# A change to a kernel

A Trainium2 kernel in raw Bass. Each change is traced through the code before it is run; then its result is given, and at the end why.

## The inputs

From the reference program:

~~~python
D_MODEL = 1024
BATCH = 1
SEQ = 256
DEPTH = 1
N_HEADS_ATTN = 8
HEAD_DIM = 64
ATTN_WIDTH = N_HEADS_ATTN * HEAD_DIM
IDX_HEADS = 8
IDX_DIM = 32
TOPK_MAX = 256
Q_BLOCK = 128
CONV_WIDTH = D_MODEL - ATTN_WIDTH
CONV_GROUPS = 8
CONV_K = 3
MIX_WIDTH = ATTN_WIDTH + CONV_WIDTH
ROPE_THETA = 500000.0
ROPE_DIM = HEAD_DIM // 4
D_FF = ((-(-8 * D_MODEL // 3)) + 255) // 256 * 256
DEEPNORM_ALPHA = (2.0 * DEPTH) ** 0.25
DEEPNORM_BETA = (8.0 * DEPTH) ** -0.25
EPS = 1e-5
NEG_INF = -1e30
IN_SPLITS = (ATTN_WIDTH, HEAD_DIM, HEAD_DIM, IDX_HEADS * IDX_DIM, IDX_DIM, IDX_HEADS,
             CONV_WIDTH, CONV_WIDTH, CONV_WIDTH)
IN_COLS = sum(IN_SPLITS)
DEPTH_2 = 2
N_MIXERS = 4
N_PER_MIXER = tuple((DEPTH_2 - m + N_MIXERS - 1) // N_MIXERS for m in range(N_MIXERS))
PLE_DIM = 256
ROPE_THETA_2 = 10000.0
EPS_2 = 1e-6
D_FF_2 = (-((-8 * D_MODEL) // 3) + 255) // 256 * 256
GLA_HEADS = 4
GLA_DK = D_MODEL // 2
GLA_DV = D_MODEL
GLA_HK = GLA_DK // GLA_HEADS
def setup_inputs(seed=0):
    out = dict(first_inputs(seed))
    for name, value in second_inputs(seed + 1).items():
        if name != "x":
            out[name + "_2"] = value
    return out
def setup_inputs(seed=0):
    import zlib
    import numpy as np
    out = dict(_drawn_inputs(seed))
    spreads = {}
    factors = {'ple_norm_2': 5.684,
     'gla_b_gate_f_2': 8.0,
     'gla_b_gate_b_2': 8.0,
     'diff_g_q_2': 3.644,
     'diff_g_k_2': 3.703,
     'diff_lam_q1_2': 2.864,
     'diff_lam_k1_2': 5.567,
     'diff_lam_k2_2': 6.176,
     'diff_g_sub_2': 2.796}
    for name, (base, spread) in spreads.items():
        noise = np.random.default_rng([zlib.crc32(name.encode()), seed]).standard_normal(out[name].shape)
        drawn = base * np.exp(spread * noise) if base else spread * noise
        out[name] = jnp.asarray(drawn.astype(out[name].dtype))
    for name, factor in factors.items():
        out[name] = (out[name] * factor).astype(out[name].dtype)
    return out
~~~

## The kernel

This version passes the check below. Parts that the changes do not touch are left out, as marked.

~~~python
from contextlib import ExitStack
import numpy as np
import concourse.bass as bass
from concourse import mybir
F32 = mybir.dt.float32
F32R = mybir.dt.float32r
ALU = mybir.AluOpType
ACT = mybir.ActivationFunctionType
AX = mybir.AxisListType.X
P = 128
T = 256
D = 1024
KT = D // P
# ... lines 14 to 21 left out
EPS1, EPS2 = 1e-5, 1e-6
GH, GDK, GDV = 4, 128, 256
# ... lines 24 to 38 left out
    at, n = {}, 0
    for name, k in rows:
        at[name] = n
# ... lines 42 to 76 left out
    def __init__(self, name, n, cols, tiles, dmas, by="split", loop=False, ahead=True, ring=True,
                 slot=None):
        self.name, self.n, self.cols, self.tiles, self.dmas = name, n, cols, tiles, dmas
# ... lines 80 to 119 left out
        ph.next = next((q for q in phases[n + 1:] if q.split), None) if ph.ahead else None
# ... lines 121 to 123 left out
class At:
# ... lines 125 to 132 left out
    def lin(self, base, per):
        return base + self.i * per if self.it is None else self.it * (2 * per) + (base + (1 + self.b) * per)
# ... lines 135 to 146 left out
def wait(eng, sem, value):
    if not isinstance(value, int) or value > 0:
        eng.wait_ge(sem, value)
class Steps:
    def __init__(self, eng, own):
        self.eng, self.own, self.n = eng, own, {}
    def seen(self, sem, k=1):
        self.n[sem.name] = self.n.get(sem.name, 0) + k
    def next(self, sem, k=1):
        self.seen(sem, k)
        self.eng.wait_ge(sem, self.n[sem.name])
    def again(self, sem=None, less=0):
        sem = sem or self.own
        wait(self.eng, sem, self.n.get(sem.name, 0) - less)
    def did(self, ins, sem=None):
        sem = sem or self.own
        self.seen(sem)
        ins.then_inc(sem, 1)
    def link(self, ins, sem=None):
        self.did(ins, sem)
        self.again(sem)
class Banks:
# ... lines 169 to 173 left out
    def claim(self, b, sem):
        self.settle(b)
        self.n[sem.name] = self.n.get(sem.name, 0) + 1
        self.last[b.name] = (sem, self.n[sem.name])
        return self.n[sem.name]
# ... lines 179 to 181 left out
def build(nc, a, out):
    ctx = ExitStack()
    with ctx:
# ... lines 185 to 188 left out
        place = {}
        def sb(name, words, dt=F32, at=None):
            o = taken[0] if at is None else at
            if at is None:
                taken[0] += (words + 7) // 8 * 8
            assert o + words <= ARENA, (name, o + words)
            place[name] = o
            return nc.alloc_sbuf_tensor_at(name, [P, words], dt, offset=BASE + 4 * o)
# ... lines 197 to 200 left out
        ones = sb("ones", P)
# ... lines 202 to 215 left out
        res = sb("res", KT * T)
# ... lines 217 to 219 left out
        mean = sb("mean", T)
        sq_sum = sb("sq_sum", T)
        rstd = sb("rstd", T + 2)
        work = sb("work", 2048)
        acthi, actlo = sb("acthi", FT * T, F32R), sb("actlo", FT * T, F32R)
        U = place["acthi"]
        xin, pin = sb("xin", 2048, at=place["work"]), sb("pin", 1024, at=U + 9600)
# ... lines 227 to 232 stand in the diff
        upad = sb("upad", 4 * (T + 2), at=U + 5376)
        conv = sb("conv", 4 * T, at=U + 6408)
        mixed = sb("mixed", KT * T, at=U + 7432)
        relu = sb("relu", 2 * 384, at=U + 9480)
        score, kept = sb("score", 384, at=U + 10248), sb("kept", 384, at=U + 10632)
        mix_sq = sb("mix_sq", KT * T, at=U)
        W = place["work"]
# ... lines 240 to 246 left out
        xlo = sb("xlo", KT * T, F32R, at=place["om"])
# ... lines 248 to 256 left out
        g_sq = sb("g_sq", 2048, at=place["olo"])
        g_rs = sb("g_rs", 1024, at=U + 8192)
        O = place["om"]
# ... lines 260 to 262 left out
        g_z = sb("g_z", T, at=place["mean"])
# ... lines 264 to 269 left out
        o_tok = sb("o_tok", 2048, at=O)
        G = [ctx.enter_context(nc.psum_tensor(f"gemm{i}", [P, 512], F32)) for i in range(4)]
        X = [ctx.enter_context(nc.psum_tensor(f"aux{i}", [P, 512], F32)) for i in range(4)]
        def sem(name):
            return ctx.enter_context(nc.semaphore(name))
        landed = [sem("landed0"), sem("landed1")]
        side_in = sem("side_in")
        late_scaled, sq_added = sem("late_scaled"), sem("sq_added")
        res_in, mod_set = sem("res_in"), sem("mod_set")
        c_in, early_in = sem("c_in"), [sem("early_in0"), sem("early_in1")]
        params_in, gates_in, const_in, x_in = sem("params_in"), sem("gates_in"), sem("const_in"), sem("x_in")
        set_zero = sem("set_zero")
        hi_ready, lo_ready = sem("hi_ready"), sem("lo_ready")
        scaled_by_c, pool_summed, dve_summed = sem("scaled_by_c"), sem("pool_summed"), sem("dve_summed")
        z_done = sem("z_done")
        tile_done = sem("tile_done")
        dve_read = sem("dve_read")
        act_step, dve_step, pool_step = sem("act_step"), sem("dve_step"), sem("pool_step")
        setup_t, c_ready_t, c_ready, p_in = sem("setup_t"), sem("c_ready_t"), sem("c_ready"), sem("p_in")
        lam_sum, lam_exp = sem("lam_sum"), sem("lam_exp")
# ... lines 290 to 297 stand in the diff
            sem("v_src"), sem("gc_ready"), sem("idx_done"), sem("relu_done"), sem("idx_acc"))
        mixed_ready, mod_done, mod_read = sem("mixed_ready"), sem("mod_done"), sem("mod_read")
        score_done, score_read, max_ready, exp_done, prob_ready = (
            sem("score_done"), sem("score_read"), sem("max_ready"), sem("exp_done"), sem("prob_ready"))
        trans_done, pt_ready, pv_done, pv_read = sem("trans_done"), sem("pt_ready"), sem("pv_done"), sem("pv_read")
# ... lines 303 to 326 left out
        def tl(buf, t, n=1, w=T):
            if isinstance(t, int):
                return buf[:, t * w:(t + n) * w]
            return buf[:, bass.ds(t * w, n * w)]
        def bc(ap, n):
            w = ap.shape[1]
            return ap.rearrange("p (r n) -> p r n", r=1).to_broadcast([P, n, w])
        def v3(ap, n):
            return ap.rearrange("p (r n) -> p r n", r=n)
# ... lines 336 to 357 left out
        def down(w):
# ... lines 359 to 373 left out
        sources = {
# ... lines 375 to 377 left out
            "out0": columns(a["w_out"][0], 0),
            "gate_up0": gate_up(a["w_gate"][0], 0, a["w_up"][0], 0), "down0": down(a["w_down"][0]),
            "gla_z": z_slab,
# ... lines 381 to 385 left out
        for k in (1, 2):
            f_in, w_p = a["ffn_w_in_2"][k - 1], a["ple_w_proj_2"][k - 1]
            sources[f"gate_up{k}"] = gate_up(f_in, 0, f_in, F)
            sources[f"down{k}"] = down(a["ffn_w_out_2"][k - 1])
            sources[f"ple_proj{k}"] = lambda i, slot, w_p=w_p: [(flat(slot, 2, D), kmaj(w_p, 0, D))]
            sources[f"ple_gate{k}"] = columns(a["ple_w_gate_2"][k - 1], 0)
        def bank_of(ph, at, t):
            if ph.tiles == 2:
                return (G[t], 72) if ph.name == "in_v" else (G[2 * at.parity + t], 512)
            if ph.tiles == 8:
                return (G + X[1:])[t % 7], T
            return G[at.parity if ph.tiles == 1 else t], T
        def quarters(ph, t):
            early = {1: (4,), 2: (2, 2), 4: (1, 1, 1, 1) if ph.name[:3] == "in_" else (2, 2, 0, 0), 8: (4,) + 7 * (0,)}
            each = early[ph.tiles]
            return range(sum(each[:t]), sum(each[:t + 1]))
        def follow(ph, at):
            if at.it is not None:
                return ph, At(at.i + 1, at.it, at.b + 1)
# ... lines 405 to 410 stand in the diff
        def _(sp):
            sp.dma_start(rows_c[0:KT, :], a["c"][0].rearrange("(r n) -> r n", n=P)).then_inc(c_in, 16)
            sp.dma_start(ident, a["shape_constants"][:, 0:P]).then_inc(c_in, 16)
            for ph in PHASES:
                if ph.by == "pool":
                    continue
                if not ph.ring:
# ... lines 418 to 420 left out
                    for dst, src in sources[ph.name](0, early[i]):
                        sp.dma_start(dst, src).then_inc(early_in[i], 16)
                    if i == 1:
                        sp.dma_start(v3(xin[:, :], 2), a["x"][0].rearrange("(t p) n -> p t n", p=P)).then_inc(x_in, 16)
# ... lines 425 to 435 left out
            for tt in range(TT):
                sp.wait_ge(out_read, 2 * (tt + 1))
                sp.dma_start(out[0, tt * P:(tt + 1) * P, :], tl(o_tok, tt, w=D)).then_inc(stored, 16)
            sp.wait_ge(stored, 16 * TT)
        @block.gpsimd
        def _(pool):
            me = Steps(pool, pool_step)
            me.did(pool.memset(ones[:, :], 1.0), set_zero)
            me.did(pool.memset(eps[:, 0:1], EPS1), set_zero)
            me.did(pool.memset(eps[:, 1:2], EPS2), set_zero)
            def rope_cosines(r):
                src, tiles, cos = ((2, (0, 1), "cos_q"), (4, (2, 3), "cos_q"), (8, (4, 7), None), (8, (5, 6), "cos_i"))[r]
# ... lines 448 to 450 left out
                if cos:
                    me.did(pool.tensor_tensor(v3(tl(rope_out, tiles[0], 2), 2), v3(tl(rope_in, tiles[0], 2), 2),
                                              bc(C(cos, T), 2), ALU.mult), rope_cos)
# ... lines 454 to 458 left out
            for t in range(KT):
                me.did(pool.tensor_scalar(tl(om, t), tl(res, t), mod[:, 8 + t:9 + t], mod[:, t:t + 1],
                                          ALU.mult, ALU.add), om_ready)
# ... lines 462 to 464 left out
            def sum_slab(i):
# ... lines 466 to 468 left out
                me.link(pool.tensor_tensor(w[:, 0:2048], w[:, 0:2048], w[:, 2048:4096], ALU.add))
                me.link(pool.tensor_tensor(w[:, 0:1024], w[:, 0:1024], w[:, 1024:2048], ALU.add))
                wait(pool, mod_done, half_free(i))
                pool.wait_ge(olo_ready, KT)
                me.did(pool.tensor_tensor(tl(macc, mod_half(i), w=512), w[:, 0:512], w[:, 512:1024], ALU.add), pool_summed)
# ... lines 474 to 486 left out
            def ffn(k):
                ph = PH[f"gate_up{k}"]
                n0 = FT * k
                def body(at):
                    for j in range(2):
                        n = at.lin(n0 + j, 2)
                        t = at.lin(j, 2)
                        wait(pool, silu_done, n + 1)
                        wait(pool, up_in, n + 1)
                        wait(pool, actlo_ready, n - 1)
                        pool.tensor_tensor(tl(prod, j), tl(sg, j), tl(ut, j), ALU.mult).then_inc(prod_done, 1)
                        if not (isinstance(t, int) and t == 0):
                            wait(pool, acthi_ready, n)
                            pool.tensor_tensor(tl(actlo, t - 1), tl(prod, 1 - j), tl(acthi, t - 1).bitcast(F32),
                                               ALU.subtract).then_inc(actlo_ready, 1)
                rounds(pool, ph, body)
# ... lines 503 to 509 stand in the diff
                me.next(sq_ready, 2)
                me.did(pool.tensor_tensor(sq_sum[:, :], tl(sq, 0), tl(sq, 1), ALU.add))
                for t in range(2, KT):
                    me.next(sq_ready)
                    me.again()
                    ins = pool.tensor_tensor(sq_sum[:, :], sq_sum[:, :], tl(sq, t), ALU.add)
                    me.did(ins) if t < KT - 1 else me.did(ins, squares_summed)
            def add_square(m, a0, slots, parity, n=None):
                wait(pool, sq_added, m + a0)
                src = tl(slots, parity)
                if isinstance(m, int) and m == 0:
                    pool.tensor_copy(sq_sum[:, :], src).then_inc(sq_added, 1)
                else:
                    last = isinstance(m, int) and m == KT - 1
                    pool.tensor_tensor(sq_sum[:, :], sq_sum[:, :], src, ALU.add).then_inc(
                        squares_summed if last else sq_added, 1)
            def sum_squares_early(name):
                n, a0, ph = me.n.get(sq_ready.name, 0), me.n.get(sq_added.name, 0), PH[name]
                def body(at):
                    for t in range(ph.tiles):
                        m = at.lin(t, ph.tiles)
                        pool.wait_ge(sq_ready, m + (n + 1))
                        add_square(m, a0, dsq, t % 2 if ph.tiles > 1 else at.parity)
                rounds(pool, ph, body)
                me.seen(sq_ready, KT)
                me.seen(sq_added, KT - 1)
                me.seen(squares_summed)
            def ple(k):
                a0 = me.n.get(sq_added.name, 0)
                for t in range(KT):
# ... lines 540 to 545 left out
                    if k == 1:
                        for m in {KT - 1: (t - 2, t - 1, t)}.get(t, (t - 2,) if t >= 2 else ()):
                            me.next(sq_ready)
                            add_square(m, a0, gsq, m % 2)
                if k == 1:
                    me.seen(sq_added, KT - 1)
                    me.seen(squares_summed)
            def late_tiles(n):
                pool.wait_ge(sd_ready, (5, 6)[n])
                for t in (4, 6):
                    me.did(pool.tensor_tensor(v3(tl(res, t, 2), 2), v3(tl(res, t, 2), 2), bc(rstd[:, 0:T], 2),
                                              ALU.mult), late_scaled)
            late_tiles(0)
            ffn(0)
            late_tiles(1)
            skip_squares("gla_z")
            sum_squares()
            pool.wait_ge(z_ready, 1)
            for d in range(2):
                me.link(pool.memset(seg[d][:, :], 1.0))
                edge = 0 if d == 0 else CH - 1
                me.did(pool.memset(v3(seg[d][:, :], 16)[:, :, edge:edge + 1], 0.0), seg_ready)
# ... lines 568 to 570 left out
            for h in range(GH):
# ... lines 572 to 574 left out
            skip_squares("gate_up1")
# ... lines 576 to 579 left out
            for r in range(8):
# ... lines 581 to 584 left out
                me.did(pool.tensor_tensor(v3(d_t1[:, :], 2), v3(tl(buf, t, 2), 2), bc(C("cos_d", T), 2),
                                          ALU.mult), qk_cos)
            skip_squares("gate_up2")
# ... lines 588 to 592 left out
        def _(act):
# ... lines 594 to 609 left out
            for n, bank in enumerate((X[0], X[1], X[2], G[1])):
                me.next(setup_t)
                me.did(act.activation(tl(res, n, w=512), bank[:, :], ACT.Copy), res_in)
# ... lines 613 to 623 left out
            def ahead(ph, at, q):
# ... lines 625 to 627 left out
                if q == 0:
                    wait(act, tile_done, at.lin(ph.tile0, ph.tiles))
                split(*nxt, q)
            def high_and_square(m, o, a0, src, hi, slots, parity):
                wait(act, om_ready, m + (o + 1))
                act.activation(tl(hi, m), src, ACT.Copy).then_inc(ohi_ready, 1)
                wait(act, sq_added, m + (a0 - 1))
                act.activation(tl(slots, parity), tl(res, m), ACT.Square).then_inc(sq_ready, 1)
            def next_seen():
                for sem_ in (om_ready, ohi_ready, sq_ready):
                    me.seen(sem_, KT)
                me.seen(sq_added, KT - 1)
            def prep(order=range(KT), free=None, squares=False, then=None, hi=ohi):
                if free:
                    wait(act, tile_done, free)
                for t in order:
# ... lines 644 to 647 left out
                    if squares:
                        me.did(act.activation(tl(sq, t), tl(res, t), ACT.Square), sq_ready)
            def root(bank, n, scale, e, dst, done=stat_done, ready=sd_ready):
                me.next(done)
                me.link(act.activation(dst, bank[:, 0:n], ACT.Ln, bias=eps[:, e:e + 1], scale=scale))
                me.did(act.activation(dst, dst, ACT.Exp, scale=-0.5), ready)
            def roots(pairs, scale, e, done=stat_done, ready=sd_ready):
                for bank, dst in pairs:
                    me.next(done)
                    me.did(act.activation(dst, bank[:, :], ACT.Ln, bias=eps[:, e:e + 1], scale=scale))
                me.again()
                for bank, dst in pairs:
                    me.did(act.activation(dst, dst, ACT.Exp, scale=-0.5), ready)
            def squares(groups, src, buf):
                for g in groups:
                    me.next(mixed_ready, 2)
                    me.did(act.activation(tl(buf, 2 * g, 2), tl(src, 2 * g, 2), ACT.Square), sq_ready)
            def group_root(groups, src, buf, scale, e, banks, then=None):
# ... lines 666 to 668 left out
                roots([(banks[n], tl(buf, 2 * g, 2)) for n, g in enumerate(groups)], scale, e)
            act.wait_ge(set_zero, 3)
            for q in range(4):
                split(PH["in_q"], At(0), q)
            act.wait_ge(mod_set, 1)
            me.again(res_in)
            for t in range(KT):
# ... lines 676 to 681 stand in the diff
                    bank, n = bank_of(ph, at, t)
                    kw = {"scale": scale_of(t)} if scale_of else {}
                    me.did(act.activation(dst_of(at, t), bank[:, 0:n], ACT.Copy, **kw), sem_)
                return one
            def gemm(name, one=None, after=None):
                ph = PH[name]
                def body(at):
                    for t in range(ph.tiles):
                        for q in quarters(ph, t):
                            ahead(ph, at, q)
                        if one:
                            one(ph, at, t)
                        if after:
                            after(at, t)
                rounds(act, ph, body)
            def scale_by_c(i):
                ph = PH[f"ada{i}"]
                act.wait_ge(side_in, 16 * (POOL_SLABS.index(i) + 1))
                for k in range(KT):
                    w = raw[ph.slot][:, 512 * k:512 * (k + 1)]
                    ins = act.activation(w, w, ACT.Copy, scale=c_act[:, k:k + 1])
# ... lines 703 to 705 left out
            me.did(act.activation(lam[:, 2:4], lam[:, 0:2], ACT.Exp), lam_exp)
# ... lines 707 to 720 left out
            for i in range(NH + 1):
                if i < NH:
                    me.next(max_ready)
                    for qt, (c0, n) in enumerate(((0, P), (P, 2 * P))):
                        ap = logit[:, 384 * (i % 2) + c0:384 * (i % 2) + c0 + n]
                        ins = act.activation(ap, ap, ACT.Exp, bias=neg_max[:, 2 * (i % 2) + qt:2 * (i % 2) + qt + 1],
# ... lines 727 to 735 left out
                    if i >= 3:
                        act.wait_ge(pv_done, i - 2)
                    me.did(act.activation(tl(prob_t, (i - 1) % 2, w=384), G[2 + (i - 1) % 2][:, 0:384],
                                          ACT.Copy), pt_ready)
# ... lines 740 to 751 stand in the diff
                    if t < KT:
                        me.did(act.activation(tl(res, t), tl(res, t), ACT.Identity, bias=b[:, t:t + 1],
                                              scale=g[:, t:t + 1]), res_ready)
                    if squares and t:
                        me.again(res_ready, less=int(t < KT))
                        me.did(act.activation(tl(sq, t - 1), tl(res, t - 1), ACT.Square), sq_ready)
            def ffn(k):
                n0 = FT * k
                def high(n, t, j):
                    wait(act, prod_done, n + 1)
                    act.activation(tl(acthi, t), tl(prod, j), ACT.Copy).then_inc(acthi_ready, 1)
                def after(at, t):
                    if t % 2 == 0:
                        return
                    j = t // 2
                    n, m = at.lin(n0 + j, 2), at.lin(j, 2)
                    wait(act, gate_in, n + 1)
                    wait(act, prod_done, n - 1)
                    act.activation(tl(sg, j), tl(gt, j), ACT.Silu).then_inc(silu_done, 1)
                    if not (isinstance(m, int) and m == 0):
                        high(n - 1, m - 1, 1 - j)
                gemm(f"gate_up{k}", after=after)
# ... lines 774 to 780 stand in the diff
            ffn(0)
            layer_norm(1, True)
            root(X[0], T + 2, 1.0 / D, 1, rstd[:, :])
            def out_gemm(name):
                o, a0 = me.n.get(om_ready.name, 0), me.n.get(sq_added.name, 0)
                gemm(name, after=lambda at, t: high_and_square(4 * at.i + t, o, a0, tl(om_next, t % 2), ohi, dsq, t % 2))
# ... lines 787 to 789 left out
            for d in range(2):
                act.wait_ge(la_read, 2 * d + 2)
                me.link(act.activation(g_b[d][:, :], g_la[d][:, :], ACT.Abs))
                me.link(act.activation(g_b[d][:, :], g_b[d][:, :], ACT.Exp, scale=-1.0))
                me.did(act.activation(g_b[d][:, :], g_b[d][:, :], ACT.Ln, bias=ones[:, 0:1]), lg_ready)
            def v_dst(buf):
                return lambda at, t: buf[:, t * D + at.i * 512:t * D + at.i * 512 + 512]
            v_scale = lambda t: rstd[:, T + t:T + t + 1]
# ... lines 798 to 800 left out
            def gla_after(at, t):
                if at.i == 1 and t == 0:
                    for d in range(2):
                        me.next(b_ready)
                        me.did(act.activation(g_la[d][:, :], g_b[d][:, :], ACT.Exp, scale=1.0 / TAU), grow_ready)
                        me.did(act.activation(g_ke[d][:, :], g_b[d][:, :], ACT.Exp, scale=-1.0 / TAU), grow_ready)
                if at.i == 1 and t == 1:
                    for d in range(2):
                        me.next(dist_ready)
                        me.did(act.activation(g_b[d][:, :], g_b[d][:, :], ACT.Exp, scale=1.0 / TAU), fall_ready)
# ... lines 811 to 815 left out
            for h in range(GH + 1):
                if h < GH:
                    me.next(kt_done)
                    me.did(act.activation(kd_tok[:, :], G[1][:, :], ACT.Copy), kt_ready)
                if h == 0:
                    wait(act, tile_done, PH["gla_r"].tile0 + 8)
                else:
                    act.wait_ge(go_read, h)
                    me.did(act.activation(tl(g_sq, 2 * h - 2, 2), tl(g_o, 2 * h - 2, 2), ACT.Square), sq_ready)
# ... lines 825 to 827 left out
            def ple(k):
                gemm(f"ple_proj{k}", evac(lambda at, t: tl(pp, t), pp_ready))
                root(X[0], T, 1.0 / D, 1, rstd[:, 0:T])
                def after(at, t):
                    n = KT * (k - 1) + 4 * at.i + t
                    act.wait_ge(ple_in, n + 1)
                    wait(act, ple_prod, n - 1)
                    act.activation(tl(sg, t % 2), tl(gt, t % 2), ACT.Sigmoid).then_inc(ple_sig, 1)
                    m = 4 * at.i + t
                    if early and m:
                        high_and_square(m - 1, o, a0, tl(om, m - 1), dhi, gsq, (m - 1) % 2)
                o, a0 = me.n.get(om_ready.name, 0), me.n.get(sq_added.name, 0)
                early = k == 1
                gemm(f"ple_gate{k}", after=after)
                if early:
                    high_and_square(KT - 1, o, a0, tl(om, KT - 1), dhi, gsq, 1)
                    next_seen()
            root(X[0], T, 1.0 / D, 1, rstd[:, 0:T])
            ffn(1)
            ple(1)
            root(X[0], T + 2, 1.0 / D, 1, rstd[:, :])
            for base, name in ((0, "diff_q"), (4, "diff_k")):
                def after(at, t, base=base):
                    buf = d_q if base == 0 else d_k
                    if t % 2 == 1:
                        r = base + 2 * at.i + t // 2
                        act.wait_ge(qk_src, 2 * r + 2)
                        if r >= 2:
                            act.wait_ge(qk_stat, r - 1)
                        me.did(act.activation(tl(d_sq, r % 2, w=512), tl(buf, 2 * (r - base), 2), ACT.Square), qk_sq)
                    if t == 3:
                        r = base + 2 * at.i
                        if r >= 2:
                            act.wait_ge(qk_normed, r)
                        roots([(X[n], tl(d_rs, n, w=512)) for n in range(2)], 1.0 / HD, 1, qk_stat, qk_sd)
                gemm(name, after=after)
            gemm("diff_v", evac(v_dst(d_v), v_ready, v_scale))
            for i in range(NH + 1):
                if i < NH:
                    me.next(max_ready)
                    for c in range(2):
                        for qt in range(2):
# ... lines 870 to 872 left out
                            ins = act.activation(tl(d_p, 4 * (i % 2) + 2 * c + qt),
                                                 G[2 * (i % 2) + c][:, qt * T:(qt + 1) * T], ACT.Exp,
                                                 bias=neg_max[:, n:n + 1], scale=HD ** -0.5,
# ... lines 876 to 892 left out
        def _(dve):
            me = Steps(dve, dve_step)
            def low(ph, at, q):
                slot, w = (ph.slot + at.parity) % 2, ph.cols // 4
                hslot = (ph.j0 + at.parity) % 2
                dve.wait_ge(hi_ready, at.lin(4 * ph.j0 + q + 1, 4))
                dve.tensor_tensor(wlo[hslot][:, q * w:(q + 1) * w], raw[slot][:, q * w:(q + 1) * w],
                                  whi[hslot][:, q * w:(q + 1) * w].bitcast(F32), ALU.subtract).then_inc(lo_ready, 1)
            def gemm(name, one=None, after=None):
                ph = PH[name]
                def body(at):
                    for t in range(ph.tiles):
                        nxt = follow(ph, at)
                        if nxt is not None:
                            for q in quarters(ph, t):
                                low(*nxt, q)
                        if one:
                            wait(dve, tile_done, at.lin(ph.tile0 + t + 1, ph.tiles))
                            one(at, t, bank_of(ph, at, t)[0])
                        if after:
                            after(at, t)
                rounds(dve, ph, body)
            def low_part(m, src, hi, lo):
                return dve.tensor_tensor(tl(lo, m), src, tl(hi, m).bitcast(F32), ALU.subtract)
            def prep(make, order=range(KT), free=None, hi=ohi, lo=olo):
                if free:
                    wait(dve, tile_done, free)
# ... lines 920 to 929 left out
            def modulate(i):
# ... lines 931 to 937 left out
                wait(dve, mod_done, half_free(i))
# ... lines 939 to 1011 left out
            for h in range(IH):
                me.next(relu_done)
                for tt, c0, n in BLOCKS:
                    w = vtok[:, 72 * tt + 64 + h:72 * tt + 65 + h]
                    r = relu[:, 384 * (h % 2) + c0:384 * (h % 2) + c0 + n]
                    if h:
                        me.again(idx_acc, less=1)
                        me.did(dve.scalar_tensor_tensor(score[:, c0:c0 + n], r, w, score[:, c0:c0 + n],
                                                        ALU.mult, ALU.add), idx_acc)
                    else:
                        me.did(dve.tensor_scalar(score[:, c0:c0 + n], r, w, None, ALU.mult), idx_acc)
            def short_conv(at, t, bank):
                u = upad[:, (T + 2) * t:(T + 2) * (t + 1)]
                me.next(gc_ready)
                me.link(dve.tensor_tensor(u[:, 2:T + 2], bank[:, 0:T], tl(gc, t), ALU.mult), dve_read)
                me.link(dve.tensor_scalar(tl(conv, t), u[:, 0:T], A("conv_w", t), None, ALU.mult))
                for j in (1, 2):
                    me.link(dve.scalar_tensor_tensor(tl(conv, t), u[:, j:j + T], A("conv_w", 4 * j + t), tl(conv, t),
                                                     ALU.mult, ALU.add))
            gemm("in_hc", short_conv)
            me.again(idx_acc)
            me.link(dve.tensor_tensor(kept[:, :], score[:, :], C("causal", 384), ALU.add))
# ... lines 1034 to 1041 left out
            me.link(dve.tensor_scalar(allow[:, :], kept[:, :], TAKEN / 1e3, NEG, ALU.is_gt, ALU.mult))
            me.did(dve.tensor_tensor(allow[:, :], allow[:, :], C("causal", 384), ALU.add))
# ... lines 1044 to 1046 left out
            def group_make(src, buf, gain):
                def make(t):
                    if t % 2 == 0:
                        me.next(sd_ready)
# ... lines 1051 to 1055 left out
            for i in range(NH + 3):
                if i < NH:
# ... lines 1058 to 1061 left out
                    me.link(dve.scalar_tensor_tensor(lg, G[i % 2][:, 0:384], HD ** -0.5, allow[:, :],
                                                     ALU.mult, ALU.add), score_read)
# ... lines 1064 to 1069 left out
                if 1 <= i <= NH:
                    me.next(exp_done)
                    s = (i - 1) % 2
                    me.link(dve.reciprocal(rsum[:, 2 * s:2 * s + 2], sums[:, 2 * s:2 * s + 2]))
# ... lines 1074 to 1083 left out
            me.link(dve.tensor_tensor(mod[:, 16:48], X[3][:, 16:48], A("b_ada", 16, 32), ALU.add), mod_read)
            me.link(dve.tensor_scalar(mod[:, 32:40], mod[:, 32:40], 1.0, None, ALU.add))
            me.did(dve.tensor_tensor(fold[:, 0:8], A("ln1_g", 0, 8), mod[:, 32:40], ALU.mult))
            me.link(dve.tensor_tensor(fold[:, 8:16], A("ln1_b", 0, 8), mod[:, 32:40], ALU.mult))
            me.did(dve.tensor_tensor(fold[:, 8:16], fold[:, 8:16], mod[:, 24:32], ALU.add))
# ... lines 1089 to 1091 left out
            me.link(dve.tensor_tensor(fold[:, 40:48], A("ln2_b", 0, 8), B("norm_mix_2", 0, 8), ALU.mult))
            for q in range(4):
                low(PH["out0"], At(0), q)
            me.again(mixed_ready)
            prep(mix_make, order=(0, 1, 2, 3))
            def residual(tiles, gate=None):
                def one(at, t, bank):
                    m = at.lin(t, tiles)
                    if gate is None:
                        ins = dve.tensor_tensor(tl(res, m), bank[:, 0:T], tl(res, m), ALU.add)
                    else:
                        g = mod[:, gate + m:gate + m + 1] if isinstance(m, int) else mod[:, bass.ds(m + gate, 1)]
                        ins = dve.scalar_tensor_tensor(tl(res, m), bank[:, 0:T], g, tl(res, m), ALU.mult, ALU.add)
                    ins.then_inc(dve_read, 1)
                return one
            def add_to_residual(name, gate=None, after=None):
                gemm(name, residual(PH[name].tiles, gate), after)
                me.seen(dve_read, PH[name].tiles * PH[name].n)
            add_to_residual("out0", 16)
# ... lines 1111 to 1116 stand in the diff
                                             ALU.subtract), centered)
                me.next(sd_ready)
                me.again(centered)
                def scaled_tiles(t):
                    if t in (0, 2):
                        me.link(dve.tensor_tensor(v3(tl(res, t, 2), 2), v3(tl(res, t, 2), 2), bc(rstd[:, 0:T], 2),
                                                  ALU.mult))
                    elif t in (4, 6):
                        me.next(late_scaled)
                g, b = (fold[:, 0:8], fold[:, 8:16]) if n == 0 else (fold[:, 32:40], fold[:, 40:48])
                def make(t):
                    scaled_tiles(t)
                    return dve.tensor_scalar(tl(om, t), tl(res, t), g[:, t:t + 1], b[:, t:t + 1], ALU.mult, ALU.add)
                prep(make, free=PH["out0" if n == 0 else "down0"].tile0 + 8)
            def root():
                me.next(sd_ready)
            def out_gemm(name, row):
                d, l = me.n.get(dve_read.name, 0), me.n.get(olo_ready.name, 0)
# ... lines 1135 to 1137 left out
                def after(at, t):
                    m = 4 * at.i + t
                    dve.wait_ge(dve_read, d + m + 1)
                    wait(dve, olo_ready, l + m - 1)
                    me.did(dve.tensor_scalar(tl(om_next, m % 2), tl(res, m), B("norm_ffn_2", row + m), None, ALU.mult),
                           om_ready)
                    if m:
                        rest(m - 1)
                add_to_residual(name, None, after)
                rest(KT - 1)
            def ffn(k):
                n0 = FT * k
                def one(at, t, bank):
                    j = t // 2
                    n = at.lin(n0 + j, 2)
                    wait(dve, silu_done if t % 2 == 0 else prod_done, n - 1)
# ... lines 1154 to 1156 left out
                    else:
                        ins = dve.tensor_tensor(dst, bank[:, 0:T], rstd[:, 0:T], ALU.mult)
                    ins.then_inc(gate_in if t % 2 == 0 else up_in, 1)
                gemm(f"gate_up{k}", one)
                if k == 0:
                    dve.wait_ge(res_ready, KT)
                d, h = me.n.get(dve_read.name, 0), me.n.get(ohi_ready.name, 0)
                def early(at, t):
# ... lines 1165 to 1167 left out
                    dve.wait_ge(dve_read, at.lin(d + 1, 1))
                    dve.tensor_scalar(tl(om, m), tl(res, m), gain, None, ALU.mult).then_inc(om_ready, 1)
                    dve.wait_ge(ohi_ready, at.lin(h + 1, 1))
                    dve.tensor_tensor(tl(olo, m), tl(om, m), tl(ohi, m).bitcast(F32), ALU.subtract).then_inc(olo_ready, 1)
                add_to_residual(f"down{k}", 40 if k == 0 else None, early if k else None)
# ... lines 1173 to 1175 left out
            def ple(k):
                gemm(f"ple_proj{k}")
                root()
# ... lines 1179 to 1181 left out
                def add(t):
                    me.next(ple_prod)
                    ins = dve.tensor_tensor(tl(res, t), tl(res, t), tl(prod, t % 2), ALU.add)
# ... lines 1185 to 1187 left out
                    me.link(ins, ple_added)
                    me.did(dve.tensor_scalar(tl(om, t), tl(res, t), B("norm_mix_2", KT + t), None, ALU.mult), om_ready)
# ... lines 1190 to 1193 left out
                def one(at, t, bank):
                    m = 4 * at.i + t
                    wait(dve, ple_sig, KT * (k - 1) + m - 1)
                    me.did(dve.tensor_tensor(tl(gt, t % 2), bank[:, 0:T], rstd[:, 0:T], ALU.mult), ple_in)
                    if m:
                        add(m - 1)
                gemm(f"ple_gate{k}", one)
                add(KT - 1)
# ... lines 1202 to 1204 left out
            root()
            me.next(z_done)
            for o in (0, 32):
                ins = dve.tensor_tensor(g_z[o:o + RANK, :], X[1][o:o + RANK, 0:T], rstd[o:o + RANK, 0:T], ALU.mult)
            me.did(ins, z_ready)
            def scaled(buf, ready, k=None):
                def one(at, t, bank):
                    m = 4 * at.i + t
                    if k is None:
                        ins = dve.tensor_tensor(tl(buf, m), bank[:, 0:T], rstd[:, 0:T], ALU.mult)
                    else:
                        ins = dve.scalar_tensor_tensor(tl(buf, m), bank[:, 0:T], k, rstd[:, 0:T], ALU.mult, ALU.mult)
                    me.did(ins, ready)
                return one
            gemm("gla_q", scaled(g_q, dve_read, GDK ** -0.5))
# ... lines 1220 to 1287 left out
            dve.wait_ge(res_ready, 2 * KT)
# ... lines 1289 to 1308 left out
            for base, name in ((0, "diff_q"), (4, "diff_k")):
                def after(at, t, base=base):
                    r = base + 2 * at.i
                    if t == 1 and r:
                        turn(r - 2)
                    if t == 3:
                        if r:
                            turn(r - 1)
                        normalize(r)
                        normalize(r + 1)
# ... lines 1319 to 1357 left out
        def _(pe):
# ... lines 1359 to 1369 left out
            def gemm(name, freed, shape="plain", olo_from=None, order=range(KT), after=None, before=None,
# ... lines 1371 to 1373 left out
                def body(at):
# ... lines 1375 to 1378 left out
                    pe.wait_ge(lo_ready, at.lin(4 * (ph.j0 + 1), 4))
                    first = isinstance(at.i, int) and at.i == 0
                    for t in range(ph.tiles):
                        bank, n = bank_of(ph, at, t)
                        if shape == "gate_up":
# ... lines 1384 to 1386 left out
                            else:
                                wait(pe, by, at.lin(FT * int(name[-1]) + t // 2 - 1, 2))
                        elif shape == "down" and not first:
                            wait(pe, freed, at.lin(base - 1, 1))
# ... lines 1391 to 1425 left out
            def stats(tok=False):
# ... lines 1427 to 1433 left out
                ins.then_inc(stat_done, 1)
            def group_stats(groups, mat, buf, ready_banks):
                for n, g in enumerate(groups):
# ... lines 1437 to 1439 left out
                    pe.matmul(bank[:, :], mat, tl(buf, 2 * g, 2), start=True, stop=True).then_inc(stat_done, 1)
# ... lines 1441 to 1452 left out
            banks.claim(X[3], mod_read)
            pe.wait_ge(params_in, 16 * (len(ROWS_A) + len(ROWS_B) + 4))
            banks.claim(G[0], dve_read)
# ... lines 1456 to 1460 left out
            for n, bank in enumerate((X[0], X[1], X[2], G[1])):
                banks.claim(bank, res_in)
                for k in range(2):
                    for tt in range(TT):
                        ins = pe.transpose(bank[:, k * T + tt * P:k * T + (tt + 1) * P],
                                           tl(xin, tt, w=D)[:, (2 * n + k) * P:(2 * n + k + 1) * P], ident)
                ins.then_inc(setup_t, 1)
            modulation(3)
            banks.claim(X[3], mod_read)
# ... lines 1470 to 1472 left out
            for layer in range(2):
                bank = X[1 + layer]
                banks.claim(bank, dve_read)
# ... lines 1476 to 1481 left out
            def rotate(r):
                bank = X[(0, 1, 2, 0)[r]]
                banks.claim(bank, rot_read)
# ... lines 1485 to 1500 left out
            for h in range(IH):
                banks.claim(G[h % 4], relu_done)
# ... lines 1503 to 1507 left out
            gemm("in_hc", dve_read)
# ... lines 1509 to 1511 left out
            def scores(i):
                banks.claim(G[i % 2], score_read)
# ... lines 1514 to 1519 left out
            for i in range(NH + 2):
# ... lines 1521 to 1524 left out
                if 1 <= i <= NH:
                    bank, lg = G[2 + (i - 1) % 2], tl(logit, (i - 1) % 2, w=384)
                    banks.claim(bank, pt_ready)
# ... lines 1528 to 1531 left out
                if i >= 2:
                    h = i - 2
                    bank, pt = X[h // 2 % 2], tl(prob_t, h % 2, w=384)
                    if h % 2 == 0:
                        banks.claim(bank, mixed_ready)
# ... lines 1537 to 1541 left out
                              skip_group_check=True).then_inc(pv_done, 1)
            def next_operand():
                OPERANDS[0] += KT
                return OPERANDS[0]
            def mean_sums(tiles):
# ... lines 1547 to 1564 stand in the diff
            gemm("out0", dve_read, olo_from=8, order=(4, 5, 6, 7, 0, 1, 2, 3),
                 after=lambda at, t: mean_sums([4 * at.i + t - 1]) if 4 * at.i + t else None)
            def ffn(k, stat):
                def after(at, t):
                    if stat and t == 0 and at.it is None and at.i == 0:
                        stats()
                gemm(f"gate_up{k}", gate_in, shape="gate_up", olo_from=next_operand(), after=after)
                STREAM[0] = banks.n[dve_read.name]
# ... lines 1573 to 1575 left out
                gemm(f"down{k}", dve_read, shape="down", before=before,
                     after=lambda at, t: mean_sums([KT - 2]) if k == 0 and at.it is None and at.i == KT - 1 else None)
# ... lines 1578 to 1586 left out
            ph = PH["gla_z"]
            slot = ph.slot
            pe.wait_ge(landed[slot], ph.landed[0])
            banks.claim(X[1], z_ready)
# ... lines 1591 to 1595 left out
            gemm("gla_q", dve_read, after=lambda at, t: stats(tok=True) if t == 0 else None)
            pe.wait_ge(z_ready, 1)
            pe.wait_ge(gates_in, 32)
            for b in range(4):
                banks.claim(X[b], la_read)
# ... lines 1601 to 1606 left out
            gemm("gla_k", dve_read)
# ... lines 1608 to 1612 left out
            def outputs(h):
                bank = X[2 + h % 2]
                banks.claim(bank, go_read)
                pe.wait_ge(st_ready, h + 1)
                first = True
                for e in range(2):
                    for tt in range(TT):
                        v = g_v[:, tt * D + h * GDV + e * P:tt * D + h * GDV + e * P + P]
# ... lines 1621 to 1634 left out
            for h in range(GH + 1):
                if h < GH:
                    banks.claim(G[0], gs_read)
# ... lines 1638 to 1643 left out
                    banks.claim(G[1], kt_ready)
# ... lines 1645 to 1651 left out
                if h < GH:
                    pe.wait_ge(kt_ready, h + 1)
                    for bank in (X[1], X[0], G[2], G[3]):
                        banks.claim(bank, u_read)
# ... lines 1656 to 1663 left out
            for h in range(GH):
# ... lines 1665 to 1670 left out
                if h % 2:
                    ins.then_inc(stat_done, 1)
# ... lines 1673 to 1686 left out
            for base, name in ((0, "diff_q"), (4, "diff_k")):
                def after(at, t, base=base):
                    r = base + 2 * at.i
                    if r == 0 and t == 0:
                        stats(tok=True)
                    if t == 1 and r:
                        partners(r - 2)
                    if t == 3:
                        if r:
                            partners(r - 1)
                        block_sums(r)
                        block_sums(r + 1)
# ... lines 1699 to 1764 left out
~~~

## The check

Each version is built for the chip and then run in the instruction-level simulator with its race detector on. The run must end, and the outputs must be finite and agree with the reference within bounds. A version can fail by a data race, a semaphore race, a deadlock, NaN or inf, wrong values, a read of memory that it has not written, or a refusal by the build. The simulator fills memory that was never written with NaN and refuses most reads of bytes that still belong to an earlier tile. The race detector takes semaphore waits and drains, with what follows from them, as order. Queue order serves between TensorE's matmuls and transposes, except in the row-tile case below; on another engine it does not order a compute instruction's write after an earlier compute instruction's read, whatever the distance. It also counts as data races, when nothing orders them, two engines on one PSUM bank and 32-partition quadrant, reads included; two matmuls from different row tiles of one tiling mode into one bank and quadrant; and two Pool instructions in which different Q7 cores both read or both write the same 16 partitions, the cores being counted from each operand's start partition. A wait on an engine's compute instruction covers its earlier compute instructions. Most reads of SBUF or PSUM bytes last written under another tensor's name are refused, padding included.

## Change 1, to the kernel above

~~~diff
--- before.py
+++ after.py
@@ -227,6 +227,7 @@
         rows_a, rows_b, rows_c = (sb(f"rows_{n}", P, at=U + 1024 + P * i) for i, n in enumerate("abc"))
         early = [sb(f"early{i}", SLAB, at=U + 1408 + SLAB * i) for i in range(2)]
         sq, pp = sb("sq", 2048, at=U), sb("pp", 2048, at=U + 4096)
+        ln_sq = sb("ln_sq", 2048, at=place["work"])
         rope_in, rope_out = sb("rope_in", 2048, at=U), sb("rope_out", 2048, at=U + 2048)
         vtok = sb("vtok", 2 * 72, at=U + 4096)
         gc = sb("gc", 4 * T, at=U + 4352)
@@ -290,8 +291,9 @@
         om_ready, ohi_ready, olo_ready = sem("om_ready"), sem("ohi_ready"), sem("olo_ready")
         sq_ready, stat_done, sd_ready = sem("sq_ready"), sem("stat_done"), sem("sd_ready")
         squares_summed = sem("squares_summed")
-        mean_done, mean_ready, centered, normed, res_ready = (
-            sem("mean_done"), sem("mean_ready"), sem("centered"), sem("normed"), sem("res_ready"))
+        mean_done, mean_ready, centered, res_ready = (
+            sem("mean_done"), sem("mean_ready"), sem("centered"), sem("res_ready"))
+        ln_sq_ready, var_ready = sem("ln_sq_ready"), sem("var_ready")
         rope_src, rope_cos, rot_done, rot_read, roped = (
             sem("rope_src"), sem("rope_cos"), sem("rot_done"), sem("rot_read"), sem("roped"))
         v_src, gc_ready, idx_done, relu_done, idx_acc = (
@@ -405,6 +407,7 @@
             if at.i + 1 < ph.n:
                 return ph, At(at.i + 1)
             return (ph.next, At(0)) if ph.next else None
+        FIRST_RES = {"out0": 7, "down0": 7 + KT}
         reader_done = {"split": lo_ready, "dve": dve_summed, "pool": pool_summed, "pe": z_done}
         block = ctx.enter_context(nc.Block())
         @block.sync
@@ -503,7 +506,7 @@
                 wait(pool, acthi_ready, n0 + FT)
                 pool.tensor_tensor(tl(actlo, FT - 1), tl(prod, 1), tl(acthi, FT - 1).bitcast(F32),
                                    ALU.subtract).then_inc(actlo_ready, 1)
-            SQ_BEFORE = {"gla_z": 4 + 4 + 4, "gate_up1": GH, "gate_up2": 4}
+            SQ_BEFORE = {"gla_z": 4, "gate_up1": GH, "gate_up2": 4}
             def skip_squares(name):
                 me.seen(sq_ready, SQ_BEFORE[name])
             def sum_squares():
@@ -676,6 +679,12 @@
                 me.did(act.activation(tl(ohi, t), tl(res, t), ACT.Identity, bias=mod[:, t:t + 1],
                                       scale=mod[:, 8 + t:9 + t]), ohi_ready)
                 me.seen(om_ready)
+            def tile_square(freed):
+                def after(at, t, tiles):
+                    m = at.lin(t, tiles)
+                    wait(act, dve_read, m + (freed + 1))
+                    act.activation(tl(ln_sq, m), tl(res, m), ACT.Square, scale=D ** -0.5).then_inc(ln_sq_ready, 1)
+                return after
             def evac(dst_of, sem_, scale_of=None):
                 def one(ph, at, t):
                     wait(act, tile_done, at.lin(ph.tile0 + t + 1, ph.tiles))
@@ -740,12 +749,12 @@
             group_root((0, 1), mixed, mix_sq, 1.0 / HD, 0, X[0:2],
                        lambda: [split(PH["out0"], At(0), q) for q in range(4)])
             prep(order=(0, 1, 2, 3))
-            gemm("out0")
+            square0 = tile_square(FIRST_RES["out0"])
+            gemm("out0", after=lambda at, t: square0(at, t, 4))
             def layer_norm(n, squares):
-                for t in range(0, KT, 2):
-                    me.next(centered)
-                    me.did(act.activation(tl(sq, t, 2), tl(res, t, 2), ACT.Square), sq_ready)
-                root(X[1], T, 1.0 / D, 0, rstd[:, 0:T])
+                me.next(var_ready)
+                me.link(act.activation(rstd[:, 0:T], rstd[:, 0:T], ACT.Ln))
+                me.did(act.activation(rstd[:, 0:T], rstd[:, 0:T], ACT.Exp, scale=-0.5), sd_ready)
                 g, b = (fold[:, 16:24], fold[:, 24:32]) if n == 0 else (A("ln2_g", 0, 8), A("ln2_b", 0, 8))
                 prep(free=PH["out0" if n == 0 else "down0"].tile0 + 8)
                 for t in range(KT + 1):
@@ -774,7 +783,8 @@
                 high(n0 + FT - 1, FT - 1, 1)
                 o, a0 = me.n.get(om_ready.name, 0), me.n.get(sq_added.name, 0)
                 early = lambda at, t: high_and_square(at.i, o, a0, tl(om, at.i), ohi, dsq, at.parity)
-                gemm(f"down{k}", after=early if k else None)
+                square0 = tile_square(FIRST_RES["down0"])
+                gemm(f"down{k}", after=early if k else lambda at, t: square0(at, t, 1))
                 if k:
                     next_seen()
             layer_norm(0, False)
@@ -1111,6 +1121,10 @@
             def layer_norm(n):
                 me.again(dve_read)
                 me.next(mean_done)
+                me.link(dve.scalar_tensor_tensor(sq_sum[:, :], X[0][:, 0:T], 1.0 / (D * D), X[0][:, 0:T],
+                                                 ALU.mult, ALU.mult))
+                me.link(dve.tensor_tensor(rstd[:, 0:T], X[1][:, 0:T], sq_sum[:, :], ALU.subtract))
+                me.link(dve.tensor_scalar(rstd[:, 0:T], rstd[:, 0:T], 0.0, EPS1, ALU.max, ALU.add), var_ready)
                 me.link(dve.tensor_scalar(mean[:, :], X[0][:, 0:T], 1.0 / D, None, ALU.mult), mean_ready)
                 for t in range(0, KT, 2):
                     me.did(dve.tensor_tensor(v3(tl(res, t, 2), 2), v3(tl(res, t, 2), 2), bc(mean[:, :], 2),
@@ -1547,18 +1561,15 @@
                 for t in tiles:
                     if t == 0:
                         banks.claim(X[0], mean_ready)
+                        banks.claim(X[1], sd_ready)
                     pe.wait_ge(dve_read, STREAM[0] + t + 1)
-                    ins = pe.matmul(X[0][:, 0:T], ones[:, :], tl(res, t), start=(t == 0), stop=(t == KT - 1))
+                    pe.matmul(X[0][:, 0:T], ones[:, :], tl(res, t), start=(t == 0), stop=(t == KT - 1))
+                    me.next(ln_sq_ready)
+                    ins = pe.matmul(X[1][:, 0:T], ones[:, :], tl(ln_sq, t), start=(t == 0), stop=(t == KT - 1))
                     if t == KT - 1:
                         ins.then_inc(mean_done, 1)
             def layer_norm():
                 mean_sums(range(KT - 1, KT))
-                banks.claim(X[1], sd_ready)
-                for t in range(KT):
-                    if t % 2 == 0:
-                        me.next(sq_ready)
-                    ins = pe.matmul(X[1][:, 0:T], ones[:, :], tl(sq, t), start=(t == 0), stop=(t == KT - 1))
-                ins.then_inc(stat_done, 1)
             group_stats((0, 1), C("blk"), mix_sq, X[0:2])
             OPERANDS = [8]
             STREAM = [banks.n[dve_read.name]]
~~~

### Trace

1. Hunks in order.
- `ln_sq`, 2048 words at `place["work"]`, is new.
- `normed` goes; `ln_sq_ready` and `var_ready` come.
- `FIRST_RES` is 7 and 15.
- `SQ_BEFORE["gla_z"]` falls from 12 to 4.
- `tile_square` (ACT) waits on `dve_read`, reads `res`, writes `ln_sq`.
- `out0` and `down0` on ACT gain it as `after`.
- ACT `layer_norm` drops four squares with their `centered` waits and a `root`; it takes `var_ready`, then Ln and Exp in `rstd`.
- DVE `layer_norm` gains three instructions over X[0], X[1], `sq_sum` and `rstd`.
- PE `mean_sums` claims X[1] and adds a second matmul per tile; PE `layer_norm` loses its sum loop and a `stat_done` increment.

2. Does the constant 7 match? Printed `dve_read` claims before `out0` are G[0], then X[1] and X[2] in the `layer` loop, making 3. `gemm("in_hc", dve_read)` adds four `short_conv` tiles, making 7. Tile m of `out0` then raises the count to 8+m, and ACT waits `m + (7 + 1)`. First trip 8, middle trip (m=4) 12, last trip 15. `down0` tile m raises it to 16+m, and ACT waits m+16. The values agree, also with `at.lin(t, 1)` in a looped round.

3. Can the new wait close a cycle? ACT at tile t first runs `ahead(ph, at, q)`, so the halves that DVE's `low` needs are already issued. DVE then does `low`, waits `tile_done` and updates `res`. PE issues tile m before `mean_sums([m-1])`, which waits for `dve_read` and `ln_sq_ready` of tile m-1. Both depend only on earlier PE work. In `out0`, tile 0 is summed after tile 1, tile 3 after tile 4, and tile 7 in `layer_norm`. For `down0`, the `before` body is left out; the printed `start=(t == 0)` calls for plain integers. No cycle shows.

4. Counts of the removed parts. The four ACT increments of `sq_ready` per layer norm are gone in both norms, and 4+4+4 becomes 4; PE's four `me.next(sq_ready)` went with them. PE's `stat_done` increment and the ACT `root` that consumed it went together. `sd_ready` still gets one increment per norm, and X[1] is still claimed once on it, so later counts keep their numbers.

5. Are the `ln_sq` bytes free? Its first write follows `dve_read` of tile 0, which follows a matmul needing all operands. In `down0` those operands include the last `actlo`, so Pool's read of `prod` precedes it. The full list of names over `work` is left out. PE reads each tile only after its `ln_sq_ready`, so no unwritten byte is read under this name.

6. PSUM and `rstd`. X[0] and X[1] are different banks, so two open groups do not clear each other's bits. DVE reads both after `mean_done`, which sits on the last matmul. ACT no longer reads X[1]. The `rstd` chain is linked on DVE, handed over by `var_ready`, linked between Ln and Exp, and released by `sd_ready`. Pool's old reads of `rstd` in norm 0 are covered by DVE's `me.next(late_scaled)` before norm 1 rewrites it.

7. Is each new operand legal? `dve.scalar_tensor_tensor(sq_sum[:, :], X[0][:, 0:T], 1.0 / (D * D), X[0][:, 0:T], ...)` takes two tensor inputs from PSUM. The Trainium skill, on the PSUM page, says a VectorE instruction may take at most one; given two, trn2 reads the second as zeros without an error. On the chip `sq_sum` would be 0 and the variance would be E[x²] with no mean² removed. That is a real fault. Whether the builder refuses it, or the simulator models it, is not stated. The next instruction has only X[1] in PSUM and is legal.

8. Who else waits on `sd_ready`, whose meaning has moved? Formerly ACT did `me.next(centered)` four times, squared the centred tiles, and only then could PE sum and ACT raise `sd_ready`. So `sd_ready` implied that all of `res` had been centred. Now DVE issues:
   - the `rstd` clamp, `var_ready`;
   - the mean, `mean_ready`;
   - the loop over t = 0, 2, 4, 6 that subtracts `mean` from `tl(res, t, 2)`, `centered`.
   `var_ready` therefore fires before any centring, and ACT's Ln, Exp and `sd_ready` can run beside the loop.

9. DVE guards itself with `me.next(sd_ready)` and `me.again(centered)` before scaling tiles 0 to 3. Pool's code is `pool.wait_ge(sd_ready, (5, 6)[n])`, then for t in (4, 6) an in-place multiply of `tl(res, t, 2)` by `rstd`, incrementing `late_scaled`. Is there another wait ahead of it? `late_tiles` has only that one, and in `late_tiles(0)` the chain behind it is ACT Exp, ACT Ln, `var_ready`, DVE clamp. None of these follows the DVE writes of `res` tiles 4 to 7.

10. By hand for norm 0: `sd_ready` reaches 5 from the Exp. DVE's t=4 step reads and writes `res[:, 1024:1536]`, and t=6 does `res[:, 1536:2048]`. Pool reads and writes the same columns. DVE's wait on `late_scaled` orders Pool before later DVE work, not DVE's centring before Pool. The mean and first subtractions may finish early, but no semaphore carries that fact to Pool. `late_tiles(1)` has the same gap for norm 1: between the two calls `ffn(0)` waits only on events before `down0` ends.

11. Does the centring race with ACT's new square of `res`? No: DVE waits `mean_done`, which follows PE's wait for the eighth `ln_sq_ready`. ACT's `prep` waits on `om_ready`, made after `me.again(centered)` and, for the late tiles, after `late_scaled`. Only Pool lost its order.

12. Weighing. The Pool/DVE overlap on `res` tiles 4 to 7 has no ordering edge in either norm, so the race detector should report it in the first layer norm whatever the timing. The double PSUM input comes a little earlier on DVE, but its effect is either a build refusal, which no printed line supports, or a finite variance error seen only at the comparison. The forecast is a data race, with a refusal by the build as the main alternative.

Verdict before the run: it fails with a data race (chance of passing: 4 in 100).

### Result

The version was refused by the build.

~~~text
AssertionError: scalar_tensor_tensor: in0 and in1 cannot both be in PSUM; an instruction reads at most one non-scalar input from PSUM (copy one to SBUF first)
  line 1773, in kernel: build(nc, a, out)
  line 902, in build: @block.vector
  line 1216, in _: layer_norm(0)
  line 1124, in layer_norm: me.link(dve.scalar_tensor_tensor(sq_sum[:, :], X[0][:, 0:T], 1.0 / (D * D), X[0][:, 0:T],
~~~

## Trying a fix

Step 7 found it: line 1124, called for `layer_norm(0)` at line 1216, passes `X[0][:, 0:T]` as in0 and in1. The square must come from an SBUF copy; `mean` already is one. Steps 9 and 10's `late_tiles` race must be closed too.

~~~diff
--- before.py
+++ after.py
@@ -556,4 +556,5 @@
             def late_tiles(n):
                 pool.wait_ge(sd_ready, (5, 6)[n])
+                pool.wait_ge(centered, KT // 2 * (n + 1))
                 for t in (4, 6):
                     me.did(pool.tensor_tensor(v3(tl(res, t, 2), 2), v3(tl(res, t, 2), 2), bc(rstd[:, 0:T], 2),
@@ -1122,9 +1123,8 @@
                 me.again(dve_read)
                 me.next(mean_done)
-                me.link(dve.scalar_tensor_tensor(sq_sum[:, :], X[0][:, 0:T], 1.0 / (D * D), X[0][:, 0:T],
-                                                 ALU.mult, ALU.mult))
+                me.link(dve.tensor_scalar(mean[:, :], X[0][:, 0:T], 1.0 / D, None, ALU.mult), mean_ready)
+                me.link(dve.tensor_tensor(sq_sum[:, :], mean[:, :], mean[:, :], ALU.mult))
                 me.link(dve.tensor_tensor(rstd[:, 0:T], X[1][:, 0:T], sq_sum[:, :], ALU.subtract))
                 me.link(dve.tensor_scalar(rstd[:, 0:T], rstd[:, 0:T], 0.0, EPS1, ALU.max, ALU.add), var_ready)
-                me.link(dve.tensor_scalar(mean[:, :], X[0][:, 0:T], 1.0 / D, None, ALU.mult), mean_ready)
                 for t in range(0, KT, 2):
                     me.did(dve.tensor_tensor(v3(tl(res, t, 2), 2), v3(tl(res, t, 2), 2), bc(mean[:, :], 2),
~~~

`mean` is written first and squared from SBUF, so no instruction reads two PSUM inputs, and X[0] is not read after `mean_ready`. Pool's waits for `centered` at 4 and 8 match four increments per norm, and DVE's centring needs nothing from Pool, so no cycle arises. The remaining risk is in left-out lines: other names over `work` beneath `ln_sq`, and the `before` body of `down0`, where `me.next(ln_sq_ready)` counts correctly only in unrolled rounds. Chance of passing: 77 in 100.

The patched version passed the check.

The pass confirms the two hunks together: the operand pair is gone and Pool waits for `centered`. The `centered` hunk was not run alone, and the patched version was not run on a chip. The patch cures the fault and keeps the change; Pool's scaling of tiles 4 and 5 again follows the centring of 6 and 7, as it did through `sd_ready` before the change. Two phrases need correcting. "`mean` already is one": the failing version writes it only after the refused line, scaled by `1.0 / D`. "needs nothing from Pool": in norm 1 it follows Pool's `late_scaled` and `actlo`, which come after the new wait of `late_tiles(0)`. That wait needs only norm 0's centring, and neither norm's centring needs Pool work behind that norm's own wait, so there is still no cycle.

## Why change 1 failed

The deciding rule is that a VectorE instruction takes at most one tensor input from PSUM; the Trainium skill's PSUM page states it, and the builder asserts it. Reading the same bank and columns twice does not exempt the line. Before the change the lines were protected because DVE's `layer_norm` read PSUM through one operand, for `mean`, and ACT took the squares' sum from X[1].

On a chip. The build refuses this version, so no program exists and nothing reaches a chip.

The trace in hindsight. Step 7 quoted the faulty line and its rule, then left open "Whether the builder refuses it". Step 12 went wrong: it placed the operand fault only "a little earlier on DVE" and said of a refusal "which no printed line supports". The check itself lists "a refusal by the build" and says that each version is built before it is run, so a refusal of that one line would come ahead of any race. Step 12 ranked the refusal below the race without grounds.

Steps 8 to 10 argue a second fault, the missing order between DVE's centring and Pool's `late_tiles`. That reasoning fits the printed lines, but no run showed the race: the first version was never built, and the patched version already has the wait on `centered`. The counts of 7 and 15 in step 2 hold on recount.

To carry over. When a change adds or alters a VectorE instruction with two tensor inputs, look up where each was allocated; two from PSUM, even the same bank and columns, break the operand rule. Rank such a fault as a build refusal ahead of any race in the same version.
